# A change to a kernel

A Trainium2 kernel in raw Bass. Each change is traced through the code before it is run; then its result is given, and at the end why.

## The inputs

From the reference program:

~~~python
D_MODEL = 1024
BATCH = 1
SEQ = 256
DEPTH = 2
CHUNK = 64
PLE_DIM = 256
EPS = 1e-6
NEG_INF = -1e30
RET_HEADS = 4
RET_QK_DIM = 64
RET_V_DIM = 128
RET_ROPE_THETA = 10000.0
CA_HEADS = 8
CA_HEAD_DIM = 64
CA_BACK_CHUNKS = 8
CA_MAX_REL = 128
SW_Q_HEADS = 16
SW_KV_HEADS = 2
SW_HEAD_DIM = 64
SW_WINDOW = 128
SW_BACK_CHUNKS = SW_WINDOW // CHUNK - 1
ROPE_THETA = 500000.0
ROPE_DIM = SW_HEAD_DIM // 4
MOE_GROUPS = 4
MOE_EXPERTS_PER_GROUP = 4
MOE_TOP_K = 2
MOE_D_FF = 512
N_EVEN = (DEPTH + 1) // 2
N_ODD = DEPTH // 2
EVEN_IN_WIDTH = 2 * RET_HEADS * RET_QK_DIM + 2 * RET_HEADS * RET_V_DIM + 3 * CA_HEADS * CA_HEAD_DIM
EVEN_MIX_WIDTH = RET_HEADS * RET_V_DIM + CA_HEADS * CA_HEAD_DIM
ODD_IN_WIDTH = (SW_Q_HEADS + 2 * SW_KV_HEADS) * SW_HEAD_DIM
ODD_MIX_WIDTH = SW_Q_HEADS * SW_HEAD_DIM
kernel_name = "hybrid_streaming_retention_chunkattn_swa_hmoe"
~~~

The reference program's inputs, by name, type and shape:

~~~text
x: float32 [1, 256, 1024]
p: float32 [2, 1, 256, 256]
norm_mix: float32 [2, 1024]
norm_ffn: float32 [2, 1024]
norm_ple: float32 [2, 1024]
final_norm: float32 [1024]
even_w_in: float32 [1, 1024, 3072]
even_ret_gn: float32 [1, 512]
even_rel_bias: float32 [1, 8, 257]
even_w_out: float32 [1, 1024, 1024]
odd_w_qkv: float32 [1, 1024, 1280]
odd_b_qkv: float32 [1, 1280]
odd_sinks: float32 [1, 16]
odd_w_out: float32 [1, 1024, 1024]
odd_b_out: float32 [1, 1024]
moe_w_group: float32 [2, 1024, 4]
moe_b_group: float32 [2, 4]
moe_w_router: float32 [2, 1024, 4, 4]
moe_b_router: float32 [2, 4, 4]
moe_w_gate: float32 [2, 4, 4, 1024, 512]
moe_w_up: float32 [2, 4, 4, 1024, 512]
moe_w_down: float32 [2, 4, 4, 512, 1024]
ple_w_proj: float32 [2, 256, 1024]
ple_w_gate: float32 [2, 1024, 1024]
~~~

## The kernel

This version passes the check below. Parts that the changes do not touch are left out, as marked.

~~~python
from contextlib import ExitStack
import numpy as np
import concourse.bass as bass
from concourse import mybir
F32 = mybir.dt.float32
F32R = mybir.dt.float32r
I32 = mybir.dt.int32
ALU = mybir.AluOpType
ACT = mybir.ActivationFunctionType
AX = mybir.AxisListType
P = 128
D = 1024
KD = D // P
SEQ = 256
TT = SEQ // P
# ... lines 16 to 19 left out
CH = 8
HD = 64
SH, SKV = 16, 2
ROT = 16
MAXREL = 128
REL_W = 3 * P - 1
G, E = 4, 4
NE = G * E
FF = 512
KF = FF // P
PD = 256
BLK = 64
SLOTS = 2 * SEQ
LAST = SLOTS - BLK
MAXOV = 8
NSLOT = 9
UN = 4096
U_IN, U_OUT0 = 0, 9
U_MOE0 = 12
U_GATE0, U_HALVES0, U_QKV, U_OUT1 = 60, 62, 63, 65
# ... lines 40 to 47 stand in the diff
    slot, before, landed, second = {}, {}, {}, {}
    last, firsts, seconds = {}, [0] * NSLOT, [0] * NSLOT
    def place(n, s):
        slot[n], before[n] = s, last.get(s)
        last[s] = n
        firsts[s] += 32 if n in (U_OUT1, U_OUT1 + 1) else 16
        landed[n] = firsts[s]
        if any(u0 <= n < u0 + 3 * NE for u0 in (U_MOE0, U_MOE1)):
            seconds[s] += 16
            second[n] = seconds[s]
    for n in range(6):
# ... lines 59 to 67 stand in the diff
SLOT, BEFORE, LANDED, SECOND = place_units()
C_ID, C_LOW, C_ONE, C_M0, C_LESS = 0, 128, 256, 384, 512
C_COSR, C_SINR, C_COSO, C_SINO, C_REV, C_PM = 528, 656, 784, 816, 848, 852
C_N = 853
# ... lines 72 to 81 left out
        half = dim // 2
# ... lines 83 to 108 left out
def odd_group(n):
    t, j = divmod(n, 4)
    par, g = divmod(j, SKV)
    return t, g, [8 * g + par + 2 * i for i in range(4)]
OV_STEPS = {"products": ["gate_up", "turned", "y", "scattered"],
            "copies": ["rows", "tanh", "y_out"],
            "vectors": ["spread", "gates", "ag", "act", "first_onehots", "onehots", "hidden", "y_low"]}
def ov_count(b, step):
    name = next(n for n in OV_STEPS if step in OV_STEPS[n])
# ... lines 118 to 123 stand in the diff
          odd_w_qkv, odd_b_qkv, odd_sinks, odd_w_out, odd_b_out, moe_w_group, moe_b_group, moe_w_router,
          moe_b_router, moe_w_gate, moe_w_up, moe_w_down, ple_w_proj, ple_w_gate, const, decay, flip, out, rel_rows):
# ... lines 126 to 128 left out
    with ExitStack() as ctx:
        def sb(name, shape, dt=F32):
            return ctx.enter_context(nc.sbuf_tensor(name, shape, dt))
        named = {}
        def sem(name):
            if name not in named:
                named[name] = ctx.enter_context(nc.semaphore(name))
            return named[name]
        W = sb("weights", [P, NSLOT, UN])
        H = sb("residual", [P, TT, D])
        XB = sb("normalised", [P, 2 * TT * D])
        C = sb("constants", [P, C_N])
# ... lines 141 to 145 left out
        ST = sb("norm_stats", [P, 7, 6])
        NSK = sb("minus_sinks", [P, SH])[:, :]
        HALF = sb("minus_half", [P, 8])
        RT = sb("router_temps", [P, 480])
        TBL = sb("block_table", [1, 17 + 2 * MAXOV], I32)
        with nc.sbuf_tensor("arena", [P, 7936], F32) as AR:
            pass
        with nc.sbuf_tensor("rows_split", [P, 2, TT, D], F32R) as HL:
            pass
# ... lines 155 to 178 stand in the diff
        B = [ctx.enter_context(nc.psum_tensor(f"bank{n}", [P, 512], F32)) for n in range(8)]
        XT = XB[:, TT * D:2 * TT * D].rearrange("p (k s) -> p k s", k=KD)
        ident = C[:, C_ID:C_ID + P]
        def ar(a, b):
            return AR[:, a:b]
        SCR = W[:, 6:8, :].rearrange("p n u -> p (n u)")
# ... lines 185 to 195 left out
        REL = AR[0:CH, 7168:7168 + 768]
# ... lines 197 to 200 left out
        SC0 = [SCR[:, 3072 + 512 * n:3584 + 512 * n] for n in range(2)]
        PT0 = [SCR[:, 4096 + 512 * n:4608 + 512 * n] for n in range(2)]
# ... lines 203 to 209 left out
        HR0 = RT[:, 180:182]
# ... lines 211 to 224 left out
        IOTA = XB[:, 2048:2048 + SLOTS]
# ... lines 226 to 235 stand in the diff
        OUTB = ar(5120, 7168).rearrange("p (t n) -> p t n", t=TT)
        def rstd(kn, t):
            return ST[:, kn, 4 + t:5 + t]
        def tok(t):
            return slice(t * P, (t + 1) * P)
# ... lines 241 to 244 left out
        def unit(n):
            return W[:, SLOT[n], :]
# ... lines 247 to 268 left out
        def ov_sem(l, name):
            return sem(f"ov{l}_{name}")
# ... lines 271 to 275 left out
        def _(sp):
# ... lines 277 to 288 left out
            def rows(n, w, a):
                put(n, unit(n).rearrange("p (k n) -> p k n", k=KD), w[:, a:a + 512].rearrange("(k p) n -> p k n", p=P))
# ... lines 291 to 296 left out
            def load(srcs, e, m, dst, done):
                s = srcs[m][e]
                if m < 2:
                    sp.dma_start(dst, s.rearrange("(p k) f -> p (k f)", p=P)).then_inc(done, 16)
# ... lines 301 to 303 left out
            def experts(l, u0):
                srcs = (wg_d, wu_d, wd_d)
                def load_half(e, m, n, half, done):
# ... lines 307 to 311 left out
                    sp.dma_start(dst, src).then_inc(done, 16)
                def half_reusable(n, half):
# ... lines 314 to 319 left out
                    else:
# ... lines 321 to 326 stand in the diff
                        half_reusable(n, half)
                        load_half(e, 2, n, half, (landed, second_landed)[half](n)[0])
                def load_part(e, m, half):
                    n = u0 + 3 * e + m
                    half_reusable(n, half)
                    load_half(e, m, n, half, (landed, second_landed)[half](n)[0])
                for e in range(NE):
                    if e == 3:
                        load_part(3, 0, 0)
                        load_part(3, 0, 1)
                        sp.wait_ge(sem("side_copied"), 4 * l + 2)
                        sp.dma_start(side_product[l, :, 0, :], XB[:, 0:D]).then_inc(sem("side_first_stored"), 16)
                        sp.wait_ge(sem("side_copied"), 4 * l + 4)
# ... lines 340 to 351 stand in the diff
                                load_part(e, m, half)
                        if e == 1 + l:
                            sp.wait_ge(*((sem("ret_out"), 2), (sem("pv1_ready"), 8))[l])
                            for k in range(2):
                                sp.dma_start(WPL[k], ple_w_proj[l, k * P:(k + 1) * P, :]).then_inc(sem("side_weights_landed"), 16)
# ... lines 357 to 359 left out
                sp.wait_ge(sem("table_ready"), 2 * l + 2)
                novf = sp.value_load(TBL[0:1, 16:17], min_val=0, max_val=MAXOV - 1)
                with sp.If(novf > 0):
                    sp.wait_ge(sem("y_ready"), NE * (l + 1))
                    sp.wait_ge(sem("gate_up_ready"), NE * (l + 1))
                    sp.wait_ge(ov_sem(l, "used"), 1)
                    with sp.Fori(0, novf) as b:
                        e = sp.value_load(TBL[0:1, bass.ds(b + (17 + MAXOV), 1)], min_val=0, max_val=NE - 1)
                        sp.wait_ge(ov_sem(l, "used"), b + 1)
                        for m in range(3):
                            load(srcs, e + l * NE, m, W[:, m, :], ov_sem(l, "landed"))
                    sp.wait_ge(sem("moe_ready"), 2 * l + 2)
            sp.dma_start(H[:, 0, :], x[0, 0:P, :]).then_inc(sem("x0_landed"), 16)
            order = [0, 512, 1536, 2048, 2560, 1024]
            for quarter in range(4):
                if quarter == 2:
                    sp.dma_start(H[:, 1, :], x[0, P:SEQ, :]).then_inc(sem("x1_landed"), 16)
# ... lines 377 to 391 left out
                sp.wait_ge(sem("side_second_stored"), 32 * (l + 1))
# ... lines 393 to 408 left out
        def _(pool):
            pool.iota(PT0[0][:, 0:P], [[1, P]], base=0, channel_multiplier=-1,
                      allow_small_or_imprecise_dtypes=True).then_inc(sem("half_set"), 1)
# ... lines 412 to 441 left out
            def experts(l):
# ... lines 443 to 453 stand in the diff
                else:
# ... lines 455 to 470 left out
        def _(pe):
            def transposes(kn, t, banks):
                if kn == 0:
                    pe.wait_ge(sem(f"x{t}_landed"), 16)
                else:
                    pe.wait_ge(sem("h_updates"), h_done(kn - 1, t))
# ... lines 477 to 574 left out
                pe.wait_ge(sem("mix0T_by_act"), t + 1)
# ... lines 576 to 584 stand in the diff
            first_quarter(0)
            first_quarter(1)
# ... lines 587 to 649 left out
            def experts(l, u0):
# ... lines 651 to 657 left out
                def side_turned():
# ... lines 659 to 700 left out
                def gathered(group, t):
# ... lines 702 to 705 left out
                    for k in range(4 * group, 4 * group + 4):
# ... lines 707 to 711 left out
                        if t == 1:
                            mm.then_inc(sem("rows_ready"), 1)
                def spread():
                    pe.wait_ge(sem("gates_ready"), l + 1)
                    pe.wait_ge(sem("rows_by_act"), 4 * (l + 1))
                    pe.wait_ge(sem("rows_by_dve"), 4 * (l + 1))
# ... lines 718 to 722 left out
                def gate_up(bank, rows, slots, second, halves, parts=(0, 1)):
                    for k in range(4 * parts[0], 4 * parts[-1] + 4):
                        if k == KD // 2:
                            second()
                        for j in range(2):
                            a = k * FF + j * (FF // 2)
                            mm = pe.matmul(bank[j * BLK:(j + 1) * BLK, :].rearrange("p (m f) -> p m f", m=2), rows[:, k, :],
                                           W[:, slots, a:a + FF // 2], start=(k == 0), stop=(k == KD - 1))
                        if k == KD // 2 - 1 and halves is not None:
                            mm.then_inc(halves, 1)
                    return mm
                def turned_back():
# ... lines 735 to 759 stand in the diff
                    s, w = landed(n)
                    pe.wait_ge(s, w)
                def wait_second(*ns):
                    for n in ns:
                        s, w = second_landed(n)
                        pe.wait_ge(s, w)
                def second_half(e, n):
# ... lines 767 to 772 stand in the diff
                    if e == 1:
                        pe.wait_ge(sem("srow_copied"), l + 1)
                    pe.wait_ge(sem("act_ready"), v)
                    if v >= 2:
                        pe.wait_ge(sem("actt_ready"), v - 1)
                    turned_back().then_inc(sem("act_turned"), 1)
# ... lines 779 to 786 stand in the diff
                    if 2 <= e < NE:
                        pe.wait_ge(sem("xe_ready"), v(1))
                        pe.wait_ge(sem("act_ready"), v(-1))
                        n = u0 + 3 * e
# ... lines 791 to 796 left out
                    if 2 <= e < NE - 1:
# ... lines 798 to 813 stand in the diff
                    n = u0 + 3 * e
# ... lines 815 to 818 left out
                def other_rows(e):
                    n = u0 + 3 * e
                    pe.wait_ge(sem("xe_ready"), NE * l + e + 1)
                    gate_up(B[gu_bank(e)], XE[:, e], pair(n), lambda: wait_second(n, n + 1), None, (1,))\
                        .then_inc(sem("gate_up_ready"), 1)
# ... lines 824 to 829 stand in the diff
                other_rows(0)
# ... lines 831 to 836 left out
                with pe.If(novf > 0):
                    pe.wait_ge(sem("ys_low_ready"), NE * (l + 1))
                    pe.drain().then_inc(ov_sem(l, "used"), 1)
                    with pe.Fori(0, novf) as b:
                        pe.wait_ge(ov_sem(l, "landed"), b * 48 + 48)
                        ov_wait(pe, l, b, "rows")
                        gate_up(B[4], XO, slice(0, 2), lambda: None, None).then_inc(ov_sem(l, "products"), 1)
                        ov_wait(pe, l, b, "act")
# ... lines 845 to 859 stand in the diff
                    pe.wait_ge(sem("xT_by_act" if half else "xT_by_dve"), 2 * kn + t + 1)
# ... lines 861 to 989 left out
        def _(act):
            def squares(kn, t):
                if kn == 0:
                    act.wait_ge(sem(f"x{t}_landed"), 16)
                else:
                    act.wait_ge(sem("h_updates"), h_done(kn - 1, t))
                if 2 * kn + t > 0:
                    act.wait_ge(sem("squares_ready"), 2 * kn + t)
                act.activation(JUNK, H[:, t, :], ACT.Square, accum_out=ST[:, kn, t:t + 1]).then_inc(sem("squares_ready"), 1)
            def xt_evac(kn, t, bank):
                act.wait_ge(sem("hT_ready"), 2 * (2 * kn + t) + 2)
                for kk in range(4):
                    i = act.activation(XT[:, 4 + kk, tok(t)], B[bank][:, tok(kk)], ACT.Copy, scale=NW[:, kn, 4 + kk:5 + kk])
                i.then_inc(sem("xT_by_act"), 1)
            def copy(dst, src):
# ... lines 1005 to 1016 stand in the diff
            dst = {0: STG[0], 1: RVV, 2: STG[1], 3: STG[0], 4: AV}
# ... lines 1018 to 1034 left out
            def pt_evac0(g):
                act.wait_ge(sem("pt0_ready"), g + 1)
                if g >= 2:
                    act.wait_ge(sem("pv0_ready"), g - 1)
# ... lines 1039 to 1045 stand in the diff
                copy(XT[:, 4:8, tok(t)], quad(B[2 * t])).then_inc(sem("mix0T_by_act"), 1)
            in_evac(0)
            in_evac(1)
            act.wait_ge(sem("rqk_turned"), 2)
            copy(RT4[:, 2:4, :].rearrange("p c s -> p (c s)"), B[5][:, :]).then_inc(sem("rqkT_by_act"), 1)
# ... lines 1051 to 1053 left out
            copy(AQT[:, 2:4, :].rearrange("p c s -> p (c s)"), B[5][:, :]).then_inc(sem("aqkT_by_act"), 1)
            act.wait_ge(sem("aqk_turned"), 4)
            copy(AKT[:, 2:4, :].rearrange("p c s -> p (c s)"), B[5][:, :]).then_inc(sem("aqkT_by_act"), 1)
# ... lines 1057 to 1073 left out
            def experts(l, u0):
                kn = 3 * l + 1
                for t in range(TT):
# ... lines 1077 to 1080 left out
                    act.activation(HSP[0][:, t, :], H[:, t, :], ACT.Copy, scale=rstd(kn, t)).then_inc(sem("hs_high"), 1)
                    if t == 0:
                        act.wait_ge(sem("pT_ready"), l + 1)
                        copy(PINT.rearrange("p k s -> p (k s)"), B[1][:, :]).then_inc(sem("pT_copied"), 1)
                for t in range(TT):
                    for half in range(2):
                        act.wait_ge(sem("side_ready"), 4 * l + 2 * t + half + 1)
                        copy(SIDE[t][half], B[4 + 2 * t + half][:, :]).then_inc(sem("side_copied"), 1)
                def rows(e, off=None, part=slice(0, KD), done="xe_ready"):
                    if off is None:
                        off = act.value_load(TBL[0:1, e:e + 1], min_val=0, max_val=LAST)
# ... lines 1092 to 1097 stand in the diff
                act.wait_ge(sem("table_ready"), 2 * l + 1)
                offs = [act.value_load(TBL[0:1, e:e + 1], min_val=0, max_val=LAST) for e in range(2)]
                act.wait_ge(sem("side_first_stored"), 16 * (l + 1))
                for half in range(2):
                    rows_evac(4 * half)
                    rows_evac(4 * half + 2)
                    act.wait_ge(sem("rows_by_act"), 4 * l + 2 * half + 2)
                    act.wait_ge(sem("rows_by_dve"), 4 * l + 2 * half + 2)
                    for e in range(2):
                        rows(e, offs[e], slice(4 * half, 4 * half + 4), ("xe_first", "xe_ready")[half])
                    if half == 0:
                        act.wait_ge(sem("g_below_max"), l + 1)
# ... lines 1110 to 1115 stand in the diff
                def step(e):
                    v = NE * l + e
                    if e < NE:
# ... lines 1119 to 1121 left out
                        act.activation(TH, B[gu_bank(e)][:, 0:256], ACT.Tanh, scale=0.5).then_inc(sem("th_ready"), 1)
                    if e < NE - 2:
                        rows(e + 2)
                    if 1 <= e <= NE:
                        act.wait_ge(sem("y_ready"), v)
# ... lines 1127 to 1132 stand in the diff
                novf = act.value_load(TBL[0:1, 16:17], min_val=0, max_val=MAXOV - 1)
                with act.If(novf > 0):
                    act.wait_ge(sem("sc_done"), (NE - 1) * (l + 1))
                    with act.Fori(0, novf) as b:
                        off = act.value_load(TBL[0:1, bass.ds(b + 17, 1)], min_val=0, max_val=LAST)
                        act.wait_ge(ov_sem(l, "used"), b + 1)
                        copy(XO, XS[:, :, bass.ds(off, BLK)]).then_inc(ov_sem(l, "copies"), 1)
                        ov_wait(act, l, b, "gate_up")
                        act.activation(TH, B[4][:, 0:256], ACT.Tanh, scale=0.5).then_inc(ov_sem(l, "copies"), 1)
                        ov_wait(act, l, b, "y")
                        copy(YS[:, 0, :], B[7][:, :]).then_inc(ov_sem(l, "copies"), 1)
# ... lines 1144 to 1147 left out
            def gate_tanh(l, t, half):
# ... lines 1149 to 1212 left out
            for c, bank in enumerate((gate_bank(1, 1), 5)):
# ... lines 1214 to 1216 left out
                act.wait_ge(sem("h_updates"), h_done(5, 1) + c)
# ... lines 1218 to 1225 left out
            act.dma_start(out[0, tok(1), 0:512], OUTB[:, 1, 0:512]).then_inc(sem("stored"), 16)
        @block.vector
        def _(dve):
            steps = [0]
            def then(ins):
                steps[0] += 1
                ins.then_inc(sem("dve_steps"), 1)
                dve.wait_ge(sem("dve_steps"), steps[0])
# ... lines 1234 to 1238 left out
            def xt_evac(kn, t, bank):
                dve.wait_ge(sem("hT_ready"), 2 * (2 * kn + t) + 1)
                dve.tensor_tensor(XT[:, 0:4, tok(t)], quad(B[bank]), NW[:, kn, 0:4].unsqueeze(2).to_broadcast([P, 4, P]),
                                  ALU.mult).then_inc(sem("xT_by_dve"), 1)
# ... lines 1243 to 1262 stand in the diff
                if u == 3:
# ... lines 1264 to 1370 left out
            def experts(l, u0):
# ... lines 1372 to 1396 left out
                CNT, NBK, CI, NI, OFF = (RT[:, 308 + 16 * n:324 + 16 * n] for n in range(5))
                S1, S2 = t3(404, 1), t3(406, 1)
                OC, OFW = RT[:, 408:424], RT[:, 424:440]
                OVE, OVR, OVO, OVW, OC2 = (RT[:, 440 + 8 * n:448 + 8 * n] for n in range(5))
# ... lines 1401 to 1425 left out
                picked(100, 2.0, ALU.is_lt).then_inc(sem("chosen"), 1)
# ... lines 1427 to 1432 left out
                then(dve.tensor_tensor(OFF, CI, CNT, ALU.subtract))
                dve.wait_ge(sem("ranks_ready"), l + 1)
                then(dve.tensor_tensor(SLT, B[1][:, 0:32].rearrange("p (t e) -> p t e", t=TT),
                                       OFF.unsqueeze(1).to_broadcast([P, TT, NE]), ALU.add))
                dve.tensor_tensor(ORD, O1, SLT, ALU.mult)
# ... lines 1438 to 1444 stand in the diff
                                             op0=ALU.is_equal, op1=ALU.add).then_inc(sem("onehots_ready"), 1)
                one = slice(0, 1)
                then(dve.tensor_scalar(OFW, OFF, float(LAST), None, ALU.min))
                dve.tensor_copy(TBL[0:1, 0:NE], OFW[one]).then_inc(sem("table_ready"), 1)
                rows_low(1, 4, KD)
                def rows_evac(k):
                    dve.wait_ge(sem("rows_ready"), 8 * l + k + 1)
                    dve.tensor_scalar(XS[:, k, :], B[k][:, :], NW[:, kn, k:k + 1], None, ALU.mult).then_inc(sem("rows_by_dve"), 1)
# ... lines 1453 to 1456 left out
                dve.tensor_tensor(GB, LG, wide(GX, 4), ALU.subtract).then_inc(sem("g_below_max"), 1)
# ... lines 1458 to 1461 left out
                dve.tensor_tensor(SEC, M2, M1, ALU.subtract).then_inc(sem("second_below_first"), 1)
# ... lines 1463 to 1478 left out
                def hidden_turned(par, done):
# ... lines 1480 to 1501 left out
                dve.wait_ge(sem("side_second_stored"), 32 * (l + 1))
# ... lines 1503 to 1505 left out
                def step(e):
                    v = NE * l + e
                    if 2 <= e < NE:
                        dve.wait_ge(sem("ys_ready"), v - 1)
                        low_part(B[7], e % 2, sem("ys_low_ready"))
                    if 1 <= e <= NE:
                        dve.wait_ge(sem("act_turned"), v)
                        if v >= 3:
                            dve.wait_ge(sem("y_ready"), v - 2)
                        hidden_turned((e - 1) % 2, sem("actt_ready"))
# ... lines 1516 to 1518 left out
                    if e < NE:
# ... lines 1520 to 1524 left out
                        hidden_rows(e % 2, gu, sem("act_ready"))
                        if e >= 2:
                            dve.wait_ge(sem("sc_done"), (NE - 1) * l + e - 1)
                        onehots(e % 2, OC[:, e:e + 1], sem("pt2_ready"))
                    if 1 <= e < NE - 1:
                        dve.wait_ge(sem("pt2_ready"), v + 1)
# ... lines 1531 to 1537 stand in the diff
                    then(dve.scalar_tensor_tensor(out=NBK, in0=CNT, scalar=float(n * BLK), in1=NBK,
# ... lines 1539 to 1557 stand in the diff
                dve.tensor_copy(TBL[0:1, 17:17 + MAXOV], OVW[one])
                dve.tensor_copy(TBL[0:1, 17 + MAXOV:17 + 2 * MAXOV], OVE[one]).then_inc(sem("table_ready"), 1)
                row_slots(OC2, OVW, OVO, OVR, OVO, OVR)
                for e in range(6, NE + 1):
                    step(e)
                for e in (NE - 2, NE - 1):
                    dve.wait_ge(sem("ys_ready"), NE * l + e + 1)
                    low_part(B[7 if e < NE - 1 else 4], e % 2, sem("ys_low_ready"))
                dve.wait_ge(sem("table_ready"), 2 * l + 2)
                novf = dve.value_load(TBL[0:1, 16:17], min_val=0, max_val=MAXOV - 1)
                with dve.If(novf > 0):
                    dve.wait_ge(sem("sc_done"), (NE - 1) * (l + 1))
                    with dve.Fori(0, novf) as b:
                        vector = lambda step: (ov_sem(l, "vectors"), ov_count(b, step)[1])
                        slot_gates(0, OC2[:, bass.ds(b, 1)], vector("spread"), vector("gates"))
                        ov_wait(dve, l, b, "tanh")
                        dve.scalar_tensor_tensor(out=AG, in0=TH, scalar=1.0, in1=B[4][:, 0:256], op0=ALU.add, op1=ALU.mult)\
                            .then_inc(ov_sem(l, "vectors"), 1)
                        ov_wait(dve, l, b, "ag")
                        hidden_rows(0, B[4], ov_sem(l, "vectors"))
                        onehots(0, OC2[:, bass.ds(b, 1)], ov_sem(l, "vectors"), vector("first_onehots"))
                        ov_wait(dve, l, b, "turned")
                        hidden_turned(0, ov_sem(l, "vectors"))
                        ov_wait(dve, l, b, "onehots")
                        ov_wait(dve, l, b, "y_out")
# ... lines 1583 to 1594 stand in the diff
            def side(l):
                return unit((U_HALVES0, U_HALVES1)[l])[:, 0:TT * D].rearrange("p (t n) -> p t n", t=TT)
            def update(l, t, half):
                c = slice(half * 512, (half + 1) * 512)
# ... lines 1599 to 1603 left out
                dve.scalar_tensor_tensor(out=H[:, t, c], in0=THG[:, t, c], scalar=0.5, in1=H[:, t, c],
                                         op0=ALU.mult, op1=ALU.add).then_inc(sem("h_updates"), 1)
# ... lines 1606 to 1614 left out
            def qkv_add(t, m):
                bank, width = ((4, 5, 0), (6, 7, 1))[t][m], (512, 512, 256)[m]
# ... lines 1617 to 1716 left out
            dve.wait_ge(sem("h_updates"), h_done(3, 0) - 1)
# ... lines 1718 to 1742 left out
                                         op0=ALU.mult, op1=ALU.add).then_inc(sem("h_updates"), 1)
                if c == 0:
                    dve.wait_ge(sem("h_updates"), h_done(5, 1))
# ... lines 1746 to 1752 left out
            dve.wait_ge(sem("h_updates"), h_done(5, 1) + 1)
# ... lines 1754 to 1775 left out
~~~

## The check

Each version is built for the chip and then run in the instruction-level simulator with its race detector on. The run must end, and the outputs must be finite and agree with the reference within bounds. A version can fail by a data race, a semaphore race, a deadlock, NaN or inf, wrong values, a read of memory that it has not written, or a refusal by the build. The simulator fills memory that was never written with NaN and refuses most reads of bytes that still belong to an earlier tile.

## Change 1, to the kernel above

~~~diff
--- before.py
+++ after.py
@@ -40,8 +40,9 @@
 U_MOE1 = 69
 U_GATE1, U_HALVES1 = 117, 119
 SCRATCH = (6, 7, 8)
-MOE_SLOTS = ((2, 3, 4, 5, 6, 7, 8, 0, 1), (3, 4, 5, 6, 0, 7, 8, 1, 2))
-BETWEEN_SLOTS, END_SLOTS = (5, 6, 0, 7, 8, 1, 2), (6, 0, 7)
+MOE_SLOTS = (2, 3, 4, 5, 6, 7, 8, 0, 1)
+BETWEEN_SLOTS, END_SLOTS = (4, 5, 6, 7, 8, 0, 1), (4, 5, 6)
+OUTSIDE = (U_MOE0 + 8, U_MOE1 + 8)
 def expert_units(u0):
     return [u0, u0 + 1] + [u0 + n for e in range(1, NE) for n in (3 * e, 3 * e + 1, 3 * e - 1)] + [u0 + 3 * NE - 1]
 def place_units():
@@ -59,9 +60,9 @@
         place(n, n)
     for n in range(2):
         place(U_OUT0 + n, n)
-    for l, (u0, after, slots) in enumerate(((U_MOE0, U_GATE0, BETWEEN_SLOTS), (U_MOE1, U_GATE1, END_SLOTS))):
-        for q, n in enumerate(expert_units(u0)):
-            place(n, MOE_SLOTS[l][q % NSLOT])
+    for u0, after, slots in ((U_MOE0, U_GATE0, BETWEEN_SLOTS), (U_MOE1, U_GATE1, END_SLOTS)):
+        for q, n in enumerate(n for n in expert_units(u0) if n not in OUTSIDE):
+            place(n, MOE_SLOTS[q % NSLOT])
         for n, s in enumerate(slots):
             place(after + n, s)
     return slot, before, landed, second
@@ -118,6 +119,8 @@
     return name, b * len(OV_STEPS[name]) + (OV_STEPS[name].index(step) + 1)
 def gu_bank(e):
     return e if e < 2 else 4 + e % 2
+def sum_bank(t, half):
+    return 2 * (1 - t) + half
 def gate_bank(t, half):
     return (4, 0)[t] + half
 def build(nc, x, p, norm_mix, norm_ffn, norm_ple, final_norm, even_w_in, even_ret_gn, even_rel_bias, even_w_out,
@@ -155,24 +158,23 @@
         SROW = sb("token_slots", [P, 2, SEQ])[:, :, :]
         WROW = sb("token_gates", [P, 2, SEQ])[:, :, :]
         YS = sb("expert_outputs", [P, 2, FF], F32R)
-        GRIDS = sb("block_grids", [P, 4, 128])
         ACTO = sb("hidden_turned_odd", [P, KF, BLK])[:, :, :]
-        sb("hidden_turned_rest", [P, KF, BLK])
+        ACTT = (sb("hidden_turned", [P, KF, BLK])[:, :, :], ACTO)
         SPREAD = sb("spread_gates", [P, 2 * SEQ])[:, :]
         PTMP = SPREAD[:, 0:SEQ]
-        sb("rows_split_rest", [P, 512])
+        PT2 = sb("scatter_onehots", [P, 2, SEQ], F32R)
+        TH, US = (sb(name, [P, 256])[:, :] for name in ("gate_tanh", "hidden"))
+        AG = C[:, C_COSR:C_COSR + 256]
         PHT = sb("gather_onehots", [P, TT, SLOTS], F32R)
         with nc.sbuf_tensor("ple_weights_first", [P, D], F32) as WP0:
             pass
         XE = sb("expert_rows", [P, 2, KD, BLK])
         XO = XE[:, 0, :, :]
-        PT2 = sb("scatter_onehots", [P, 2, SEQ], F32R)
-        sb("side_turned", [P, 2 * SEQ])
+        XD = sb("weights_rest", [P, 2 * D])
+        WP1 = XD[:, D:2 * D]
         GATES = sb("slot_gates", [P, 2])
-        with nc.sbuf_tensor("ple_weights_second", [P, D], F32) as WP1:
-            pass
-        ACTT = (sb("hidden_turned", [P, KF, BLK])[:, :, :], ACTO)
-        TH, AG, US = (sb(name, [P, 256])[:, :] for name in ("gate_tanh", "gate_silu", "hidden"))
+        ZERO = sb("zero_column", [P, 1], F32R)
+        IOTA16 = RT[:, 0:NE]
         LASTSQ, FIRSTSQ = RT[:, 0:1], RT[:, 1:2]
         SM = RT[:, 80:144].rearrange("p (n h) -> p n h", n=4)
         ES = RT[:, 144:176].rearrange("p (t h) -> p t h", t=TT)
@@ -226,10 +228,10 @@
         TMP = XB[:, 2560:3584].rearrange("p (t s) -> p t s", t=TT)
         PH = PHT[:, :, :]
         HSP = [HL[:, part] for part in range(2)]
-        GRID = [GRIDS[:, n, :] for n in range(4)]
+        GRID = [SPREAD[:, n * 128:(n + 1) * 128] for n in range(2)]
         PINT = ar(6656, 7168).rearrange("p (k s) -> p k s", k=2)
         PIN = ar(6144, 6656).rearrange("p (t n) -> p t n", t=TT)
-        WPL = (WP0[:, :], WP1[:, :])
+        WPL = (WP0[:, :], WP1)
         SIDE = ((XB[:, 0:512], XB[:, 512:1024]), (ar(6144, 6656), XB[:, 3584:4096]))
         THG = ar(0, 2048).rearrange("p (t n) -> p t n", t=TT)
         FW = ar(4096, 5120)
@@ -321,6 +323,9 @@
                         l0, e0, m0 = before[0]
                         done = ("y_halves", "y_ready") if m0 == 2 else ("gate_up_halves", "gate_up_ready")
                         sp.wait_ge(sem(done[half]), NE * l0 + e0 + 1)
+                def outside(f):
+                    s = srcs[2][l * NE + 2][256 * (f // 2):256 * (f // 2) + 256, :].rearrange("(p c) d -> p c d", c=2)
+                    sp.dma_start(H[:, f - 2, :], s[:, f - 2, :]).then_inc(sem("down2_rest_landed"), 16)
                 def load_down(e):
                     n = u0 + 3 * e + 2
                     for half in range(2):
@@ -340,12 +345,24 @@
                         for half in range(2):
                             sp.dma_start(side_product[l, :, 1, 512 * half:512 * half + 512], SIDE[1][half])\
                                 .then_inc(sem("side_second_stored"), 16)
+                        sp.wait_ge(sem("side_second_stored"), 32 * (l + 1))
+                        sp.dma_start(XD[:, :], srcs[2][l * NE + 2][0:256, :].rearrange("(p c) d -> p (c d)", c=2))\
+                            .then_inc(sem("down2_landed"), 16)
+                        sp.wait_ge(sem("seeded"), 4 * l + 2)
+                        outside(2)
                         for half in range(2):
                             load_part(3, 1, half)
-                            load_part(2, 2, half)
                             load_part(4, 0, half)
                             load_part(4, 1, half)
                         load_down(3)
+                    elif e == 5:
+                        load_part(5, 0, 0)
+                        load_part(5, 0, 1)
+                        sp.wait_ge(sem("seeded"), 4 * l + 4)
+                        outside(3)
+                        load_part(5, 1, 0)
+                        load_part(5, 1, 1)
+                        load_down(4)
                     elif e != 4:
                         for half in range(2):
                             for m in range(2):
@@ -443,11 +460,8 @@
                 pool.wait_ge(sem("logits_ready"), l + 1)
                 pool.iota(IOTA, [[1, SLOTS]], base=0, channel_multiplier=0,
                           allow_small_or_imprecise_dtypes=True).then_inc(sem("iota_ready"), 1)
-                pool.wait_ge(sem("rows_ready"), 8 * (l + 1))
-                pool.iota(GRID[0], [[1, MAXOV], [0, NE]], base=0, channel_multiplier=0,
-                          allow_small_or_imprecise_dtypes=True).then_inc(sem("grids_ready"), 1)
-                pool.iota(GRID[1], [[0, MAXOV], [1, NE]], base=0, channel_multiplier=0,
-                          allow_small_or_imprecise_dtypes=True).then_inc(sem("grids_ready"), 1)
+                pool.iota(IOTA16, [[1, NE]], base=0, channel_multiplier=0,
+                          allow_small_or_imprecise_dtypes=True).then_inc(sem("iota_ready"), 1)
                 pool.wait_ge(sem("moe_ready"), 2 * (l + 1))
                 if l == 0:
                     pool.dma_start(BQ, bcast(odd_b_qkv)).then_inc(sem("row_landed"), 16)
@@ -576,9 +590,9 @@
             def unread_zeros(n):
                 for _ in range(n):
                     pe.matmul(B[7][:, 0:P], SC0[0][:, 0:P], SC0[0][:, 0:P], start=True, stop=True)
-            pe.wait_ge(sem("zeros_set"), 1)
+            pe.wait_ge(sem("start_set"), 1)
             unread_zeros(9)
-            pe.wait_ge(sem("zeros_set"), 2)
+            pe.wait_ge(sem("start_set"), 2)
             transposes(0, 0, (4, 5))
             unread_zeros(2)
             pe.wait_ge(sem("xT_by_dve"), 1)
@@ -735,25 +749,35 @@
                     for c in range(2):
                         mm = pe.transpose(B[6][:, c * P:(c + 1) * P], US[:, c:2 * P:2], ident)
                     return mm
-                def down(bank, hid, wd, second, halves):
+                def down(bank, hid, rows, second, halves):
                     for f in range(KF):
                         if f == KF // 2:
                             second()
                         for half in range(2):
                             mm = pe.matmul(bank[half * BLK:(half + 1) * BLK, :], hid[:, 2 * (f % 2) + f // 2, :],
-                                           wd[:, f, half * 512:(half + 1) * 512], start=(f == 0), stop=(f == KF - 1))
+                                           rows(f)[:, half * 512:(half + 1) * 512], start=(f == 0), stop=(f == KF - 1))
                         if f == KF // 2 - 1 and halves is not None:
                             mm.then_inc(halves, 1)
                     return mm
-                def scatter(par, start, t, stop=False, ready=None):
+                def open_sums(t):
+                    for half in range(2):
+                        r = slice(64 * half, 64 * half + 64)
+                        mm = pe.matmul(B[sum_bank(t, half)][:, :], ZERO[r, 0:1].to_broadcast([64, P]), HSP[0][r, 0, 0:512],
+                                       start=True, stop=False)
+                    mm.then_inc(sem("sums_open"), 1)
+                def scatter(par, t, stop=False, ready=None):
                     for part in range(2):
                         if ready is not None:
                             pe.wait_ge(sem(ready[part]), NE * (l + 1))
                         for half in range(2):
                             r = slice(half * BLK, (half + 1) * BLK)
-                            mm = pe.matmul(B[2 * t + half][:, :], PT2[r, par, tok(t)], (YS, PHT)[part][r, par, :],
-                                           start=start and part == 0, stop=stop and part == 1)
+                            mm = pe.matmul(B[sum_bank(t, half)][:, :], PT2[r, par, tok(t)], (YS, PHT)[part][r, par, :],
+                                           start=False, stop=stop and part == 1)
                     return mm
+                def down_rows(n):
+                    if n in OUTSIDE:
+                        return lambda f: XD[:, f * D:(f + 1) * D] if f < 2 else H[:, f - 2, :]
+                    return lambda f: unit(n)[:, f * D:(f + 1) * D]
                 def pair(n):
                     return slice(SLOT[n], SLOT[n + 1] + 1, SLOT[n + 1] - SLOT[n])
                 def wait_unit(n):
@@ -767,6 +791,9 @@
                     if e == NE - 1:
                         turned(e)
                         scattered(e)
+                    if e == 2:
+                        pe.wait_ge(sem("act_ready"), NE * l + 2)
+                        open_sums(1)
                     wait_second(n, n + 1)
                 def turned(e):
                     v = NE * l + e
@@ -779,8 +806,10 @@
                 def scattered(e):
                     pe.wait_ge(sem("pt2_ready"), NE * l + e - 1)
                     pe.wait_ge(sem("ys_low_ready"), NE * l + e - 1)
-                    scatter(e % 2, e == 2, 0)
-                    scatter(e % 2, e == 2, 1).then_inc(sem("sc_done"), 1)
+                    if e == 2:
+                        pe.wait_ge(sem("seeded"), 4 * (l + 1))
+                    scatter(e % 2, 0)
+                    scatter(e % 2, 1).then_inc(sem("sc_done"), 1)
                 def step(e):
                     def v(after=0):
                         return NE * l + e + after
@@ -798,16 +827,21 @@
                         scattered(e)
                     if e >= 1:
                         n = u0 + 3 * (e - 1) + 2
-                        wait_unit(n)
+                        if n in OUTSIDE:
+                            pe.wait_ge(sem("down2_landed"), 16 * (l + 1))
+                        else:
+                            wait_unit(n)
                         pe.wait_ge(sem("actt_ready"), v())
                         if v() >= 2 and e < NE:
                             pe.wait_ge(sem("ys_low_ready"), v(-1))
                         def second():
                             if e == NE - 1:
                                 turned(NE)
-                            wait_second(n)
-                        down(B[7 if e < NE else 4], ACTT[(e - 1) % 2], unit(n).rearrange("p (k d) -> p k d", k=KF), second,
-                             sem("y_halves")).then_inc(sem("y_ready"), 1)
+                            if n in OUTSIDE:
+                                pe.wait_ge(sem("down2_rest_landed"), 32 * (l + 1))
+                            else:
+                                wait_second(n)
+                        down(B[7 if e < NE else 4], ACTT[(e - 1) % 2], down_rows(n), second, sem("y_halves")).then_inc(sem("y_ready"), 1)
                     if e == NE:
                         scattered(e)
                 def first_rows(e):
@@ -824,6 +858,11 @@
                 gathered(0, 0)
                 gathered(0, 1)
                 gathered(1, 0)
+                if l == 0:
+                    pe.wait_ge(sem("start_set"), 6)
+                pe.wait_ge(sem("rows_by_act"), 4 * l + 2)
+                pe.wait_ge(sem("rows_by_dve"), 4 * l + 2)
+                open_sums(0)
                 first_rows(0)
                 gathered(1, 1)
                 first_rows(1)
@@ -845,15 +884,15 @@
                         pe.matmul(B[7][:, :], PT2[:, 1, 0:P], YS[:, 1, :], start=True, stop=True)
                         turned_back().then_inc(ov_sem(l, "products"), 1)
                         ov_wait(pe, l, b, "hidden")
-                        down(B[7], ACTT[0], W[:, 2, :].rearrange("p (k d) -> p k d", k=KF), lambda: None, None).then_inc(ov_sem(l, "products"), 1)
+                        down(B[7], ACTT[0], lambda f: W[:, 2, f * D:(f + 1) * D], lambda: None, None).then_inc(ov_sem(l, "products"), 1)
                         ov_wait(pe, l, b, "y_low")
                         ov_wait(pe, l, b, "onehots")
-                        scatter(0, False, 0)
-                        scatter(0, False, 1).then_inc(ov_sem(l, "products"), 1)
+                        scatter(0, 0)
+                        scatter(0, 1).then_inc(ov_sem(l, "products"), 1)
                         pe.drain().then_inc(ov_sem(l, "used"), 1)
                 pe.wait_ge(sem("pt2_ready"), NE * (l + 1))
                 for t in range(TT):
-                    scatter(1, False, t, stop=True, ready=("ys_ready", "ys_low_ready")).then_inc(sem("moe_ready"), 1)
+                    scatter(1, t, stop=True, ready=("ys_ready", "ys_low_ready")).then_inc(sem("moe_ready"), 1)
             def ple(l, gate, halves):
                 kn = 3 * l + 2
                 def gate_part(n, t, half):
@@ -1005,12 +1044,12 @@
                 return act.activation(dst, src, ACT.Copy)
             act.dma_start(NW[:, 0, :], norm_mix[0].rearrange("(p k) -> p k", p=P)).then_inc(sem("first_norm_landed"), 16)
             act.dma_start(REL[:, 0:257], even_rel_bias[0]).then_inc(sem("rel_moved"), 16)
-            act.wait_ge(sem("zeros_set"), 1)
+            act.wait_ge(sem("start_set"), 1)
             copy(SC0[1][:, 0:1], SC0[0][:, 0:1])
             act.wait_ge(sem("first_norm_landed"), 16)
             xt_evac(0, 0, 5)
             squares(0, 0)
-            act.wait_ge(sem("rel_reversed"), 2)
+            act.wait_ge(sem("start_set"), 4)
             act.dma_start(rel_rows, REL[:, 384:384 + REL_W]).then_inc(sem("rel_moved"), 16)
             xt_evac(0, 1, 7)
             squares(0, 1)
@@ -1039,7 +1078,7 @@
                 copy(PT0[g % 2][:, :], B[probs_bank(g)][:, :]).then_inc(sem("pt0_copied"), 1)
             def rg_tanh(t):
                 act.wait_ge(sem("in_ready"), 10 + t + 1)
-                act.wait_ge(sem("rstd_halved"), 1)
+                act.wait_ge(sem("start_set"), 5)
                 act.activation(THR[:, t, :], B[2 + t][:, :], ACT.Tanh, scale=HR0[:, t:t + 1]).then_inc(sem("rg_tanh"), 1)
             def mix_evac0(t):
                 act.wait_ge(sem("mix0_turned"), t + 1)
@@ -1092,6 +1131,10 @@
                     if NE * l + e >= 2:
                         act.wait_ge(sem("gate_up_ready"), NE * l + e - 1)
                     copy(XE[:, e % 2, part], XS[:, part, bass.ds(off, BLK)]).then_inc(sem(done), 1)
+                def seed(t):
+                    act.wait_ge(sem("sums_open"), 2 * l + t + 1)
+                    for half in range(2):
+                        copy(B[sum_bank(t, half)][:, :], H[:, t, half * 512:(half + 1) * 512]).then_inc(sem("seeded"), 1)
                 def rows_evac(k):
                     act.wait_ge(sem("rows_ready"), 8 * l + k + 1)
                     act.activation(XS[:, k, :], B[k][:, :], ACT.Copy, scale=NW[:, kn, k:k + 1]).then_inc(sem("rows_by_act"), 1)
@@ -1110,6 +1153,7 @@
                         act.activation(RT[:, 20:28], RT[:, 20:28], ACT.Exp).then_inc(sem("g_exp"), 1)
                         act.wait_ge(sem("second_below_first"), l + 1)
                         act.activation(RT[:, 84:86], RT[:, 84:86], ACT.Exp).then_inc(sem("second_exp"), 1)
+                        seed(0)
                 act.wait_ge(sem("srow_ready"), l + 1)
                 copy(SROW.rearrange("p c s -> p (c s)"), B[6][:, :])
                 act.activation(WROW.rearrange("p c s -> p (c s)"), B[7][:, :], ACT.Copy, scale=0.5).then_inc(sem("srow_copied"), 1)
@@ -1127,6 +1171,8 @@
                         if e >= 3:
                             act.wait_ge(sem("sc_done"), (NE - 1) * l + e - 2)
                         copy(YS[:, (e - 1) % 2, :], B[7 if e < NE else 4][:, :]).then_inc(sem("ys_ready"), 1)
+                    if e == 1:
+                        seed(1)
                 for e in range(NE + 1):
                     step(e)
                 act.wait_ge(sem("table_ready"), 2 * l + 2)
@@ -1243,20 +1289,23 @@
             def add_rows(t, half, bank):
                 hh = H[:, t, half * 512:(half + 1) * 512]
                 dve.tensor_tensor(hh, hh, B[bank][:, :], ALU.add).then_inc(sem("h_updates"), 1)
-            dve.memset(SC0[0][:, 0:P], 0.0).then_inc(sem("zeros_set"), 1)
+            def summed_rows(t, half):
+                dve.tensor_copy(H[:, t, half * 512:(half + 1) * 512], B[sum_bank(t, half)][:, :]).then_inc(sem("h_updates"), 1)
+            dve.memset(SC0[0][:, 0:P], 0.0).then_inc(sem("start_set"), 1)
             dve.wait_ge(sem("half_set"), 1)
-            dve.tensor_scalar(ident, PT0[0][:, 0:P], 0.0, None, ALU.is_equal).then_inc(sem("zeros_set"), 1)
+            dve.tensor_scalar(ident, PT0[0][:, 0:P], 0.0, None, ALU.is_equal).then_inc(sem("start_set"), 1)
             dve.wait_ge(sem("first_norm_landed"), 16)
             for t in range(TT):
                 xt_evac(0, t, 4 + 2 * t)
                 if t == 0:
                     dve.wait_ge(sem("rel_moved"), 16)
-                    dve.tensor_copy(REL[:, 384 + 127:384 + REL_W], REL[:, 256:0:-1]).then_inc(sem("rel_reversed"), 1)
-                    dve.tensor_copy(REL[:, 384:384 + 127], REL[:, 256:257].to_broadcast([CH, 127])).then_inc(sem("rel_reversed"), 1)
+                    dve.tensor_copy(REL[:, 384 + 127:384 + REL_W], REL[:, 256:0:-1]).then_inc(sem("start_set"), 1)
+                    dve.tensor_copy(REL[:, 384:384 + 127], REL[:, 256:257].to_broadcast([CH, 127])).then_inc(sem("start_set"), 1)
                 mean_square(0, t)
             dve.wait_ge(sem("const_landed"), 16)
             dve.wait_ge(sem("rstd_ready"), 2)
-            dve.tensor_scalar(HR0, ST[:, 0, 4:6], 0.5, None, ALU.mult).then_inc(sem("rstd_halved"), 1)
+            dve.tensor_scalar(HR0, ST[:, 0, 4:6], 0.5, None, ALU.mult).then_inc(sem("start_set"), 1)
+            dve.tensor_scalar(ZERO[:, :], C[:, C_ONE:C_ONE + 1], 0.0, None, ALU.mult).then_inc(sem("start_set"), 1)
             dst = {0: STG[0], 1: RVV, 2: STG[1], 3: STG[0], 4: AV}
             def in_evac(u):
                 dve.wait_ge(sem("in_ready"), 2 * u + 1)
@@ -1438,7 +1487,7 @@
                 then(dve.tensor_tensor(SLT2, O2, SLT, ALU.mult))
                 dve.tensor_reduce(S1, ORD, AX.X, ALU.add)
                 then(dve.tensor_reduce(S2, SLT2, AX.X, ALU.add))
-                dve.wait_ge(sem("iota_ready"), l + 1)
+                dve.wait_ge(sem("iota_ready"), 2 * (l + 1))
                 for t in range(TT):
                     then(dve.tensor_scalar(TMP[:, t, :], IOTA, S2[:, t, :], None, ALU.is_equal))
                     dve.scalar_tensor_tensor(out=PH[:, t, :], in0=IOTA, scalar=S1[:, t, :], in1=TMP[:, t, :],
@@ -1531,7 +1580,9 @@
                         slot_gates((e + 1) % 2, OC[:, e + 1:e + 2])
                 for e in range(6):
                     step(e)
-                g3 = [g.rearrange("p (b e) -> p b e", b=MAXOV) for g in GRID]
+                blocks = IOTA16[:, 0:MAXOV].unsqueeze(2).to_broadcast([P, MAXOV, NE])
+                experts = IOTA16.unsqueeze(1).to_broadcast([P, MAXOV, NE])
+                valid, grid = (g.rearrange("p (b e) -> p b e", b=MAXOV) for g in GRID)
                 wide_e = lambda a: a.unsqueeze(1).to_broadcast([P, MAXOV, NE])
                 then(dve.tensor_scalar(NBK, CNT, float(BLK), None, ALU.is_gt))
                 for n in range(2, SEQ // BLK):
@@ -1539,19 +1590,18 @@
                                                   op0=ALU.is_gt, op1=ALU.add))
                 then(dve.tensor_tensor_scan(NI, ones, NBK, 0.0, ALU.mult, ALU.add))
                 then(dve.tensor_tensor(NBK, NI, NBK, ALU.subtract))
-                dve.wait_ge(sem("grids_ready"), 2 * (l + 1))
-                then(dve.tensor_tensor(g3[2], g3[0], wide_e(NBK), ALU.is_ge))
-                then(dve.tensor_tensor(g3[3], g3[0], wide_e(NI), ALU.is_lt))
-                then(dve.tensor_tensor(g3[2], g3[2], g3[3], ALU.mult))
-                then(dve.tensor_tensor(g3[3], g3[2], g3[1], ALU.mult))
-                then(dve.tensor_reduce(OVE, g3[3], AX.X, ALU.add))
-                then(dve.tensor_tensor(g3[3], g3[2], wide_e(CI), ALU.mult))
-                then(dve.tensor_reduce(OVR, g3[3], AX.X, ALU.add))
-                then(dve.tensor_tensor(g3[3], g3[0], wide_e(NBK), ALU.subtract))
-                then(dve.scalar_tensor_tensor(out=g3[3], in0=g3[3], scalar=float(BLK), in1=wide_e(OFF),
+                then(dve.tensor_tensor(valid, blocks, wide_e(NBK), ALU.is_ge))
+                then(dve.tensor_tensor(grid, blocks, wide_e(NI), ALU.is_lt))
+                then(dve.tensor_tensor(valid, valid, grid, ALU.mult))
+                then(dve.tensor_tensor(grid, valid, experts, ALU.mult))
+                then(dve.tensor_reduce(OVE, grid, AX.X, ALU.add))
+                then(dve.tensor_tensor(grid, valid, wide_e(CI), ALU.mult))
+                then(dve.tensor_reduce(OVR, grid, AX.X, ALU.add))
+                then(dve.tensor_tensor(grid, blocks, wide_e(NBK), ALU.subtract))
+                then(dve.scalar_tensor_tensor(out=grid, in0=grid, scalar=float(BLK), in1=wide_e(OFF),
                                               op0=ALU.mult, op1=ALU.add))
-                then(dve.tensor_tensor(g3[3], g3[3], g3[2], ALU.mult))
-                then(dve.tensor_reduce(OVO, g3[3], AX.X, ALU.add))
+                then(dve.tensor_tensor(grid, grid, valid, ALU.mult))
+                then(dve.tensor_reduce(OVO, grid, AX.X, ALU.add))
                 then(dve.tensor_scalar(OVO, OVO, float(BLK), None, ALU.add))
                 then(dve.tensor_scalar(OVW, OVO, float(LAST), None, ALU.min))
                 dve.tensor_copy(TBL[0:1, 16:17], NI[one, NE - 1:NE])
@@ -1583,12 +1633,12 @@
                         low_part(B[7], 0, ov_sem(l, "vectors"))
                 kn = 3 * l + 2
                 dve.wait_ge(sem("moe_ready"), 2 * l + 1)
-                add_rows(0, 0, 0)
-                add_rows(0, 1, 1)
+                summed_rows(0, 0)
+                summed_rows(0, 1)
                 dve.wait_ge(sem("moe_ready"), 2 * l + 2)
-                add_rows(1, 0, 2)
+                summed_rows(1, 0)
                 xt_evac(kn, 0, gate_bank(0, 0))
-                add_rows(1, 1, 3)
+                summed_rows(1, 1)
                 mean_square(kn, 0)
                 xt_evac(kn, 1, gate_bank(1, 0))
                 mean_square(kn, 1)
~~~

### Trace

1. Hunks in order.
- Slots: one `MOE_SLOTS`, new `BETWEEN_SLOTS`, `END_SLOTS`; `OUTSIDE` = units 20 and 77 (expert 2's down matrix) get no slot.
- `sum_bank(t, half)`: t=0 gives banks 2, 3; t=1 gives banks 0, 1.
- SBUF: `GRIDS` removed, `XD` [P, 2048] new, `WP1` = `XD[:, D:2D]`, `AG` = `C[:, 528:784]`, `ZERO`, `IOTA16` = `RT[:, 0:16]`, `GRID` inside `SPREAD`.
- SP: `outside(f)` loads into `H[:, f-2, :]`, a load into `XD`; semaphores `down2_landed`, `down2_rest_landed`, `seeded`.
- Pool: the grid iotas and their `rows_ready` wait replaced by the `IOTA16` iota on `iota_ready`.
- PE: `start_set`; `open_sums`, `scatter` always `start=False`, `down_rows`; waits on `seeded`, `down2_*`.
- ACT: `start_set` 1, 4, 5; `seed(t)` copies `H` into the sum banks.
- DVE: `summed_rows` replaces `add_rows`; six `start_set` increments; `iota_ready` at 2(l+1); grids from broadcasts of `IOTA16`.

2. Slots. 48 − 1 = 47 units; q=46 gives `MOE_SLOTS[1]` = 3, so the next slot is 4, where `BETWEEN_SLOTS` and `END_SLOTS` start. Pairs: (e0) 2,3; (e1) 4,5; down0 6; (e2) 7,8; down1 0; (e3) 1,2; (e4) 3,4; down3 5; (e5) 6,7; down4 8. From e=3 on each pair sits at q = 8+... with q mod 9 in {1, 4, 7} for e ≥ 4, giving slots (3,4), (6,7), (0,1), all ascending. `pair` forms a positive step. Layer 1 now begins at slot 2 after `BETWEEN_SLOTS` ended at 1; reuse waits come from `BEFORE`, and part of `half_reusable` is left out.

3. `start_set`. All six increments are on DVE: memset 1, ident 2, two REL copies 3 and 4, `HR0` 5, `ZERO` 6. The Trainium skill, "PSUM — Partial Sum Buffer", states that the VectorE queue is strict FIFO, so the waits 1, 2, 4, 5, 6 name the intended instructions. The `ZERO` write reads `C` after `const_landed`, and PE waits for 6 before `open_sums(0)`.

4. `open_sums(0)`, l=0. It overwrites banks 2, 3, filled by `gathered(0, ·)`. Evacuation: ACT does k=0, 2 and DVE the odd ones; `rows_by_act` ≥ 2 and `rows_by_dve` ≥ 2 cover banks 0 to 3. `first_rows(0)` uses `gu_bank(0)` = 0, outside 2, 3. The two matmuls use row tiles 0 and 64 into different banks, so no two row tiles share a bank. M = 128, N = 512: all written-bits are set. Whether the builder accepts a zero-step stationary operand (`ZERO[r, 0:1].to_broadcast([64, P])`) the Trainium skill does not say; that remains a build risk.

5. `seed(0)`. It waits `sums_open` ≥ 2l+1, incremented on the last matmul; matmuls complete in program order. ACT writes fp32 into PSUM, a legal write, leaving the bits set, so `scatter` with `start=False` adds onto the residual. Deadlock? What PE needs from ACT before `open_sums(0)`, the first-half evacuations of k=0 and 2 last, ACT issues before `seed(0)`; no cycle there.

6. `open_sums(1)` in `second_half(2)`, banks 0, 1. It waits `act_ready` ≥ 2: `hidden_rows(1, ...)` has read bank 1, and bank 0 earlier. ACT's tanh of expert 1 precedes through `th_ready`. `seed(1)` closes ACT `step(1)` and needs `sums_open` 2. Before it ACT issues `rows(2)` (step 0), which PE's `step(2)` waits for, and the YS copy after `y_ready` 1 from PE `step(1)`. Expert 2's gate and up units load before the e=3 branch, so SP's `seeded` wait does not block them. `scattered(2)` waits `seeded` ≥ 4, after `open_sums(1)` in the same step. No cycle.

7. `H` as weight space. `outside(2)` follows `seeded` ≥ 2, `outside(3)` follows `seeded` ≥ 4, so the seed reads finish first. Can `outside(3)` at e=5 block? It follows `load_part(5, 0, ·)` into slot 6, whose previous user is down0: `y_ready` 1, from step 1. PE's step 3 needs `down2_rest_landed` 32, reached without step 3. Other readers of `H` in the expert phase (`rows_low` among them) are partly left out. `summed_rows` writes `H` after `moe_ready`, which follows the down matmuls. Rows: f=0,1 from rows 0:256 with c=0,1; f=2,3 from rows 256:512 with c=0,1, matching `XD` and `outside`.

8. `XD` over `WP1`. The load waits `side_second_stored`, after `side_copied` 4l+4, after the side matmuls that read `WPL`. In layer 1 `WPL[1]` reloads at e=2 after `pv1_ready` 8, far past layer 0's step 3. Ordered.

9. `IOTA16` = `RT[:, 0:16]`. Pool writes it after only `pool.wait_ge(sem("logits_ready"), l + 1)`; the removed block carried `rows_ready` 8(l+1), and its target was a private tensor. Who else holds `RT[:, 0:16]`? The printed names are `LASTSQ`, `FIRSTSQ` (columns 0, 1), whose uses are left out. ACT's exps work on `RT[:, 20:28]` and `RT[:, 84:86]`, and `t3(404, 1)` shows router temporaries carved from `RT`; the offsets of `LG` and `GX` are left out. With `GB` at 20:28, the columns below 20 are not shown to be free or taken. The question stays open on printed lines.

10. `AG` = `C[:, 528:784]` covers `C_COSR` and `C_SINR` only; `C_COSO` starts at 784. Retention rotary tables serve layer 0's mixer, finished before experts. Layer 1's tables stay intact.

11. `GRID` in `SPREAD[:, 0:256]`, which is also `PTMP`. Both are DVE accesses. Neighbours: DVE `step(5)` ends with `slot_gates(0, OC[:, 6:7])` after `pt2_ready` ≥ v+1, which orders `onehots`. The first grid write comes after several `then(...)` steps, whose waits on `dve_steps` follow later instructions on the FIFO queue. After the block, `then(OVW)` closes the last grid read before `row_slots` and `step(6)`. The bodies of `slot_gates` and `row_slots` are left out.

12. `iota_ready`. Formerly one increment per layer; now two Pool iotas each add 1, and DVE waits for 2(l+1): values 2 and 4, needing both. No partial count is waited on. The Trainium skill, "GPSIMD Engine Reference", warns that consecutive Pool instructions are no barrier, but the two iotas write different tensors.

13. Overflow loop. `scatter(0, ·)` adds into the same open banks; `gate_up` uses bank 4, `down` bank 7. The final `scatter(1, t, stop=True)` raises `moe_ready`. `summed_rows(0, ·)` reads banks 2, 3 at `moe_ready` 2l+1 while PE writes banks 0, 1 for t=1: different banks. `gate_bank(1, ·)` = 0, 1 are now tile 1's sums, formerly tile 0's. `transposes(kn, 1, ...)` waits `h_updates` at `h_done(kn-1, 1)`, which covers both `summed_rows(1, ·)` reads. The gate projections for t=1 follow `xT_by_*` of tile 1, later still.

14. Space. Removed words: 512 + 256 + 512 + 512 + 1024 + 256 = 3072; added 2048 + 1. The total shrinks, but tensors after the freed `arena` and `rows_split` alias those bytes, and their order has changed. After `AR` and `HL` are released, the placement of `SROW`, `YS`, `PT2`, `TH`, `US`, `PHT` is the allocator's. If they start at `AR`'s base: 512+512+1024+256+256+512+512+256+256 = 4096 before `PHT`; the old list gives 512+512+1024+512+256+256+512+512 = 4096 too. `WP0` 5120:6144, `XE` 6144:7168, `XD` 7168:9216, running 1280 words into `HL`. Old `WP1` began at 8194, also inside `HL`'s first part. Hence `WP1` now sits at 8192:9216, nearly as before. `ZERO` lands at 9218, inside `HSP[0]` (7936:9984), which ACT rewrites each layer with `hs_high` after `ZERO` was written once at the start. `open_sums` then reads `ZERO`, whose bytes were last written under `rows_split`, while reading `HSP[0]` itself.

15. Weighing. Step 14 holds on every schedule if the pad tensors' purpose is read rightly: `ZERO` is written, overwritten through `HL`, then read in `open_sums(0)`. Its value is harmless since `seed` overwrites the banks, but the simulator refuses most reads of bytes owned by another tile. This ranks above the possible race of step 9 and the build risk of step 4. The forecast is a refused read at `open_sums(0)`.

Verdict before the run: it reads memory that it has not written, or goes out of bounds (chance of passing: 36 in 100).

### Result

The version read memory that it had not written, or went out of bounds.

~~~text
RuntimeError: Attempt to read data for sbuf tensor rows_split (id: 21) accessed memory that's potentially conflicting with
  - token_slots (line 134, 
~~~

## Trying a fix

The message, cut after `token_slots (line 134,`, refuses a read of `rows_split`, not of `ZERO`. `arena` and `rows_split` are released one after the other, so both start where `token_slots` starts: `HSP[0][:, 0, 0:512]` is words 0:512, exactly `SROW`. `ZERO` comes after 8194 words, outside both. `open_sums(0)` runs before `spread()`, so it still finds the rows. `open_sums(1)` stands in step 2, after ACT wrote `SROW` and PE waited for `srow_copied`; its `HSP[0]` operand is the fault. This repair uses 512 finite float32r columns alive at both calls. `PHT[:, 1, :]` holds gather one-hots; its next writer, likely `low_part` in DVE `step(3)`, waits `ys_ready` 2, hence `y_ready` 2, raised after `open_sums(1)`. Half 0 would race with `step(2)`. The one helper serves both calls.

~~~diff
--- before.py
+++ after.py
@@ -763,5 +763,5 @@
                     for half in range(2):
                         r = slice(64 * half, 64 * half + 64)
-                        mm = pe.matmul(B[sum_bank(t, half)][:, :], ZERO[r, 0:1].to_broadcast([64, P]), HSP[0][r, 0, 0:512],
+                        mm = pe.matmul(B[sum_bank(t, half)][:, :], ZERO[r, 0:1].to_broadcast([64, P]), PHT[r, 1, :],
                                        start=True, stop=False)
                     mm.then_inc(sem("sums_open"), 1)
~~~

`PHT[r, 1, :]` has the same 512 columns, partitions and dtype, is written before `gathered(0, 1)`, and adds exact zeros. Its overwrite is ordered after `open_sums(1)` through `y_ready` and `ys_ready`, so no count or space changes. What the first stop may have hidden remains: the `IOTA16` columns of `RT`, the use of `H` as weight space, and the grids in `SPREAD`. The `IOTA16` columns weigh most, as their other holders are left out. Chance of passing: 80 in 100.

The patched version passed the check.

The pass confirms that the refused read is gone and that nothing it hid fails this check; the patched version was not run on a chip. The patch quiets the check and keeps the change whole. The program computes the same as before: `ZERO` cancels either finite operand, and `seed` then overwrites the banks, so by the printed code the sums do not depend on which operand is read. "adds exact zeros" is false: `start=True` writes them. The next writer of `PHT[:, 1, :]` and the race of half 0 are guessed from the left-out `low_part`.

## Why change 1 failed

The rule comes from the check: most reads under one tensor's name are refused while the bytes belong to another. Before the change, the printed expert code had no such late read of the rows. Only the checker objected: the read was ordered after the `SROW` write. The matmul leaves the written-bits set, and ScalarE writes leave them unchanged, as the Trainium skill, "PSUM — Partial Sum Buffer", states.

The trace in hindsight. Right outcome, wrong cause: steps 14 and 15 blamed `ZERO`, not the `HSP[0]` operand, on a guessed placement.

Counted in words from the base that `arena` and `rows_split` share, in step 14: "`HSP[0]` (7936:9984)" is false; it spans 0:2048. "`XE` 6144:7168, `XD` 7168:9216" is false; `WP0` is released, giving 5120:6144 and 6144:8192. "`ZERO` lands at 9218" should be about 8194, outside `HL`, so ACT's `hs_high` writes do not touch it. "Old `WP1` began at 8194, also inside `HL`'s first part" is false; it began at about 7170, outside `HL`. `WP1` now sits at 7168:8192, not 8192:9216, and `XD` does not run into `HL`. "The total shrinks" is false: 8194 becomes 8195 words, before padding; the 3072 counts the released `ple_weights_second`, so only 2048 words were removed.

Step 15: "at `open_sums(0)`" is likely false; `SROW` is written before `open_sums(1)` only.

The patched version keeps `ZERO` and passes, so that fault does not exist. It also builds with the broadcast stationary operand (step 4) and shows no race on `IOTA16` in the simulator (step 9, resting on left-out lines).

To carry over. When a new instruction reads a released, aliased tensor, even as a don't-care operand, place each released tensor from the base left by the one released before it, and check at every call which name last wrote those bytes.
